# A change to a kernel

A Trainium2 kernel in raw Bass. Each change is traced through the code before it is run; then its result is given, and at the end why.

## The inputs

From the reference program:

~~~python
D_MODEL = 1024
BATCH = 1
SEQ = 256
DEPTH = 2
GRID_W = 64
CTX_LEN = 256
N_EVEN = (DEPTH + 1) // 2
N_ODD = DEPTH // 2
RMS_EPS = 1e-6
POOL_WIDTH = D_MODEL // 2
POOL_WINDOWS = (2, 4, 8, 16)
POOL_GROUP = POOL_WIDTH // len(POOL_WINDOWS)
HG_WIDTH = D_MODEL // 2
HG_HEAD_DIM = 128
HG_HEADS = HG_WIDTH // HG_HEAD_DIM
HG_CHUNK = 64
AB_IN = POOL_WIDTH + 5 * HG_WIDTH
AB_MIX = POOL_WIDTH + HG_WIDTH
ATT_HEAD_DIM = 128
ATT_HEADS = D_MODEL // ATT_HEAD_DIM
ATT_KV_HEADS = 2
ATT_GROUP = ATT_HEADS // ATT_KV_HEADS
ATT_IN = (ATT_HEADS + 2 * ATT_KV_HEADS) * ATT_HEAD_DIM
Q_BLOCK = 128
ROPE_THETA = 10000.0
FFN_HIDDEN = ((8 * D_MODEL + 3 * 256 - 1) // (3 * 256)) * 256
F32 = jnp.float32
CHUNK = 64
D_PLE = 256
N_EVEN_2 = (DEPTH + 1) // 2
N_ODD_2 = DEPTH // 2
D_FF = 2816
A_HEADS = 8
A_KV_HEADS = 2
A_GROUP = A_HEADS // A_KV_HEADS
A_HEAD_DIM = 64
A_WIDTH = A_HEADS * A_HEAD_DIM
A_KV_WIDTH = A_KV_HEADS * A_HEAD_DIM
A_WINDOW = 128
B_WIDTH = 512
B_BLOCKS = 8
def setup_inputs(seed=0):
    out = dict(first_inputs(seed))
    for name, value in second_inputs(seed + 1).items():
        if name != "x":
            out[name + "_2"] = value
    return out
def setup_inputs(seed=0):
    import zlib
    import numpy as np
    out = dict(_drawn_inputs(seed))
    spreads = {}
    factors = {'norm_g': 3.676,
     'hg_lower': 8.0,
     'hg_onorm_g': 8.0,
     'att_qnorm_g': 8.0,
     'att_knorm_g': 8.0,
     'ple_bg_2': 8.0,
     'a_sinks_2': 8.0,
     'b_conv_b_2': 4.898,
     'b_ba_2': 64.0,
     'b_bx_2': 45.448,
     'c_norm_g_2': 25.493}
    for name, (base, spread) in spreads.items():
        noise = np.random.default_rng([zlib.crc32(name.encode()), seed]).standard_normal(out[name].shape)
        drawn = base * np.exp(spread * noise) if base else spread * noise
        out[name] = jnp.asarray(drawn.astype(out[name].dtype))
    for name, factor in factors.items():
        out[name] = (out[name] * factor).astype(out[name].dtype)
    return out
~~~

## The kernel

This version passes the check below. Parts that the changes do not touch are left out, as marked.

~~~python
from contextlib import ExitStack
import numpy as np
import concourse.bass as bass
from concourse import mybir
F32 = mybir.dt.float32
F32R = mybir.dt.float32r
U8 = mybir.dt.uint8
ALU = mybir.AluOpType
ACT = mybir.ActivationFunctionType
AX = mybir.AxisListType
P = 128
D = 1024
DT = D // P
T = 256
T2 = 2 * T
CTX, LAT, BOTH = slice(0, T), slice(T, T2), slice(0, T2)
CHUNK_COLS = 2048
SLOTS = 6
# ... lines 19 to 28 left out
STAGES = [("ada_first", 8), ("mix0_in", 12), ("ada_rest", 40), ("mix0_out", 4), ("ffn0_lat", FF_CHUNKS), ("ffn0_ctx", FF_CHUNKS),
# ... lines 30 to 32 left out
START, _n = {}, 0
for _name, _count in STAGES:
    START[_name] = _n
# ... lines 36 to 38 left out
SMALL = {}
_at = 0
for _name, _width in [("cvec", 16), ("ada_b", 96), ("norm_g", 64), ("lower", 16), ("pool_scale", 4),
# ... lines 42 to 45 left out
    SMALL[_name] = slice(_at, _at + _width)
# ... lines 47 to 58 left out
    def mark(self, name, key=None, by=1):
        self.raised[name] = self.raised.get(name, 0) + by
        self.marks[name, key] = self.raised[name]
        return by
    def at(self, name, key=None):
        return 1 if self.counts is None else self.counts[name, key]
class Order:
    def __init__(self, sem):
        self.sem, self.n = sem, 0
    def step(self):
        self.n += 1
        return 1
def bc(ap, shape):
    return ap.broadcast_to(shape)
def build(nc, stream, small, xt, consts, masks, extra, out, counts=None, stop=None, dbg=None):
    with ExitStack() as stack:
        sb = lambda name, shape, dt=F32: stack.enter_context(nc.sbuf_tensor(name, shape, dt))
        S = Signals(nc, stack, counts)
        ARENA_COLS = 24832
        def same_place(name, shape):
            with nc.sbuf_tensor(name, shape, F32R) as rounded:
                return rounded
        RING_R = same_place("ring_r", [P, SLOTS, CHUNK_COLS])
        ring = sb("ring", [P, SLOTS, CHUNK_COLS])
        AR_R = same_place("AR_r", [P, ARENA_COLS])
        AR = sb("AR", [P, ARENA_COLS])
        X = sb("X", [P, DT, T2])
        H_R = same_place("H_r", [P, DT, T2])
        H = sb("H", [P, DT, T2])
        SQ_R = same_place("SQ_r", [P, DT, T2])
        SQ = sb("SQ", [P, DT, T2])
        RI = sb("RI", [P, T2])
# ... lines 91 to 97 stand in the diff
        TMP = sb("TMP", [P, 64])
        ZERO = sb("ZERO", [P, P])
        PS = stack.enter_context(nc.psum_tensor("PS", [P, 8, 512], F32))
        IDENT, ONES, ROPE, CAUSAL = (CO[:, i * P:(i + 1) * P] for i in range(4))
        sm = lambda name: SM[:, SMALL[name]]
        mod_of = lambda kind, k, s: GV[:, kind, k, s:s + 1]
        STREAM = {0: LAT, 1: CTX}
        arrived = [S[f"chunk_arrived_{i}"] for i in range(SLOTS)]
        multiplied = S["chunk_multiplied"]
        ffn_silu = S["ffn_silu"]
        ffn_hidden = S["ffn_hidden"]
        ffn_gated = S["ffn_gated"]
# ... lines 110 to 113 left out
        for name, count in STAGES:
            if name.startswith(("ffn", "ple")) or name in ("mix0_in", "mix2_in", "mix3_in"):
                SPLIT_BASE[name] = chunks
                chunks += 4 if name.startswith("ple") else count
        def arena(at, *shape, of=AR):
            n = int(np.prod(shape))
            assert at + n <= ARENA_COLS
            v = of[:, at:at + n]
            if len(shape) == 1:
                return v
            names = "abcd"[:len(shape)]
            return v.rearrange(f"p ({' '.join(names)}) -> p {' '.join(names)}",
# ... lines 126 to 131 stand in the diff
        G_HI, G_LO = (arena(18432 + 1024 * i, 2, 2, T, of=AR_R) for i in range(2))
        def need_chunk(eng, n):
            eng.wait_ge(arrived[n % SLOTS], 16 * (n // SLOTS + 1))
        def need_product(eng, n):
            eng.wait_ge(multiplied, n + 1)
        def pe_chunk_tokens_move(pe, n, x, cols, bank, width):
            need_chunk(pe, n)
            for j in range(2):
                o = PS[:, bank + j, 0:width] if width == T2 else PS[:, bank, j * T:(j + 1) * T]
                for k in range(DT):
                    ins = pe.matmul(o, ring[:, n % SLOTS, k * 256 + j * P:k * 256 + (j + 1) * P],
                                    x[:, k, cols], start=(k == 0), stop=(k == DT - 1))
            ins.then_inc(multiplied, 1)
        def pe_chunk_tokens_stay(pe, n, x, first, tiles, bank):
            need_chunk(pe, n)
            for t in range(tiles):
                for k in range(DT):
                    ins = pe.matmul(PS[:, bank + t // 2, (t % 2) * 256:(t % 2 + 1) * 256],
                                    x[:, k, first + t * P:first + (t + 1) * P],
                                    ring[:, n % SLOTS, k * 256:(k + 1) * 256],
                                    start=(k == 0), stop=(k == DT - 1))
            ins.then_inc(multiplied, 1)
        GROUPS = DT // 2
        pair = lambda q: slice(2 * q, 2 * q + 2)
        norm_bank = lambda cols: 7 if cols == LAT else 6
        def pe_norm(pe, tag, cols, bank=None):
            bank = norm_bank(cols) if bank is None else bank
            for k in range(DT):
                if k % 2 == 0:
                    pe.wait_ge(S["squares"], S.at("squares", (tag, k // 2)))
# ... lines 162 to 183 stand in the diff
                o = PS[:, bank, j * T:(j + 1) * T]
                for k in range(DT):
                    if i + j == 0 and k % 2 == 0:
                        pe.wait_ge(S["x_lo"], S.at("x_lo", (tag, k // 2)))
                    w = slice(k * 256 + j * P, k * 256 + (j + 1) * P)
                    w_hi, w_lo = W_HI[i % 3][:, w], RING_R[:, (START[tag] + i) % SLOTS, w]
                    pe.matmul(o, w_hi, X_HI[:, k, :], start=(k == 0), stop=False)
                    pe.matmul(o, w_hi, X_LO[:, k, :], start=False, stop=False)
                    ins = pe.matmul(o, w_lo, X_HI[:, k, :], start=False, stop=(k == DT - 1))
            ins.then_inc(multiplied, 1)
        def pe_chunk_split_wide(pe, i, bank, stay):
            pe.wait_ge(split_lo, SPLIT_BASE["mix0_in"] + i + 1)
            w_hi, w_lo = W_HI[i % 3], RING_R[:, (START["mix0_in"] + i) % SLOTS, :]
            for j in range(NCH if stay else 2):
                o = PS[:, bank + j // 2, (j % 2) * 256:(j % 2 + 1) * 256] if stay else PS[:, bank + j, :]
                for k in range(DT):
                    if i + j == 0 and k % 2 == 0:
                        pe.wait_ge(S["x_lo"], S.at("x_lo", ("mix0_in", 1, k // 2)))
                    w = slice(k * 256, (k + 1) * 256) if stay else slice(k * 256 + j * P, k * 256 + (j + 1) * P)
                    ts = slice(j * P, (j + 1) * P) if stay else BOTH
# ... lines 204 to 206 left out
            ins.then_inc(multiplied, 1)
        def pe_ffn(pe, tag, earlier=None):
            n0, c = START[tag], FFN_INDEX[tag]
# ... lines 210 to 212 left out
            def gate_up(d, i, r):
                for half in range(2):
                    n = n0 + i + half
                    need_split(r, i + half)
                    for j in range(2):
                        o = PS[:, 4 + 2 * d + half, j * T:(j + 1) * T]
                        for k in range(DT):
                            if i + half + j == 0 and k % 2 == 0:
                                pe.wait_ge(S["x_lo"], S.at("x_lo", (tag, k // 2)))
                            w = slice(k * 256 + j * P, k * 256 + (j + 1) * P)
                            w_hi, w_lo = W_HI[(i + half) % 3][:, w], RING_R[:, n % SLOTS, w]
# ... lines 224 to 226 left out
                    ins.then_inc(multiplied, 1)
            def down(d, i, last, r):
                n = n0 + i
                need_split(r, i)
                for f in range(2):
                    for m in range(DT):
                        o = PS[:, m // 2, (m % 2) * T:(m % 2 + 1) * T]
                        w = slice(f * D + m * P, f * D + (m + 1) * P)
                        w_hi, w_lo = W_HI[i % 3][:, w], RING_R[:, n % SLOTS, w]
# ... lines 236 to 238 left out
                ins.then_inc(multiplied, 1)
# ... lines 240 to 252 left out
        def sp_load(sp, n, i, wait, slot):
            if wait is not None:
                sp.wait_ge(multiplied, wait)
            src = stream[bass.ds(i, 1), :, :].rearrange("o p n -> p (o n)")
            sp.dma_start(ring[:, slot, :], src).then_inc(arrived[slot], 16)
        def sp_stream(sp, first, count, shift):
            n = first
            while n < first + count and (n < SLOTS or (first + count - n) % SLOTS or n % SLOTS):
                sp_load(sp, n, n - shift, n + 1 - SLOTS if n >= SLOTS else None, n % SLOTS)
                n += 1
            rounds = (first + count - n) // SLOTS
            if rounds:
                with sp.Fori(0, rounds) as r:
                    for j in range(SLOTS):
                        sp_load(sp, n + j, r * SLOTS + (n + j - shift), r * SLOTS + (n + j + 1 - SLOTS), j)
        def act_rinv(act, order, tag, cols, eps, bank=None):
            bank = norm_bank(cols) if bank is None else bank
            act.wait_ge(S["feature_sums"], S.at("feature_sums", tag))
            act.activation(RI[:, cols], PS[:, bank, 0:T], ACT.Ln, scale=1.0 / D, bias=EPS[:, eps:eps + 1]).then_inc(order.sem, order.step())
            act.wait_ge(order.sem, order.n)
            act.activation(RI[:, cols], RI[:, cols], ACT.Exp, scale=-0.5).then_inc(S["rinv"], S.mark("rinv", tag))
        def act_squares(act, tag, src, cols, after=None):
# ... lines 275 to 281 left out
        def act_round_output(act, tag, nxt, cols, gain, shift):
            for q in range(GROUPS):
                act.wait_ge(S["scaled"], S.at("scaled", (tag, q)))
                for k in (2 * q, 2 * q + 1):
                    ins = act.activation(X_HI[:, k, :], SQ[:, k, cols], ACT.Identity, scale=gain(k), bias=shift(k))
                    if k % 2:
                        ins.then_inc(S["x_hi"], S.mark("x_hi", (nxt, q)))
        def act_split_chunk(act, tag, i, r=0, turns=0):
            n = START[tag] + i
            act.wait_ge(arrived[n % SLOTS], turns * 16 + 16 * (n // SLOTS + 1))
            act.wait_ge(multiplied, r + (START[tag] + max(i - 2, 0)))
            act.activation(W_HI[i % 3], ring[:, n % SLOTS, :], ACT.Identity).then_inc(split_hi, 1)
        def dve_split_chunk(dve, tag, i, r=0):
            n = START[tag] + i
            dve.wait_ge(split_hi, r + (SPLIT_BASE[tag] + i + 1))
            dve.tensor_tensor(RING_R[:, n % SLOTS, :], ring[:, n % SLOTS, :], W_HI[i % 3], ALU.subtract).then_inc(split_lo, 1)
# ... lines 298 to 303 left out
        def act_split_input(act, tag, x, done, after=None):
            act.wait_ge(multiplied, START[tag] - done)
            for q in range(GROUPS):
                if after:
                    act.wait_ge(S[after[0]], S.at(after[0], (after[1], q)))
                act.activation(X_HI[:, pair(q), :], x[:, pair(q), :], ACT.Identity).then_inc(S["x_hi"], S.mark("x_hi", (tag, q)))
# ... lines 310 to 314 left out
        def act_ffn(act, order, tag, earlier=None):
            n0 = START[tag]
            def silu(it, r=0):
                act.wait_ge(multiplied, r + (n0 + max(3 * it - 1, 0) + 1))
                act.activation(GATE[:, it % 2, :], PS[:, 4 + 2 * (it % 2), :], ACT.Silu).then_inc(ffn_silu, 1)
# ... lines 320 to 322 left out
            act_table(act, order, ACT.Silu)
# ... lines 324 to 335 left out
        def dve_ffn(dve, tag):
            n0, g0 = START[tag], FFN_INDEX[tag] * FF_STEPS
            def gating(it, steps=0, r=0):
                d = it % 2
                dve.wait_ge(ffn_silu, steps + (g0 + it + 1))
                dve.wait_ge(multiplied, r + (n0 + (3 * it if it else 1) + 1))
                if it >= 2:
                    dve.wait_ge(multiplied, r + (n0 + 3 * it - 1))
# ... lines 344 to 352 left out
            def step(it, steps=0, r=0):
                dve_split_chunk(dve, tag, 3 * it + 2, r)
                gating(it, steps, r)
                for i in range(3 * it + 3, min(3 * it + 5, FF_CHUNKS)):
                    dve_split_chunk(dve, tag, i, r)
# ... lines 358 to 378 left out
        def dve_modulate(dve, order, tag, s, g, sh, nxt=None):
# ... lines 380 to 394 left out
        def take_modulation(dve, order, bank, lo, hi):
            dve.tensor_tensor(MOD[:, lo:hi, :], PS[:, bank, 0:2 * (hi - lo)].rearrange("p (a b) -> p a b", b=2),
                              bc(sm("ada_b")[:, lo:hi].unsqueeze(2), [P, hi - lo, 2]), ALU.add).then_inc(order.sem, order.step())
            dve.wait_ge(order.sem, order.n)
        def fold_modulation(dve, order, layer, kinds):
            ng = lambda i: bc(sm("norm_g")[:, layer * 32 + i * 8:layer * 32 + (i + 1) * 8].unsqueeze(2), [P, DT, 2])
# ... lines 401 to 424 left out
        SB = arena(16384 + 2304 + 1024 + 576, 2, T + 32)
        E2 = SQ[:, :, :].rearrange("p (s a) n -> p s (a n)", s=2)
        W2 = H[:, :, :].rearrange("p (s a) n -> p s (a n)", s=2)
        STEPS = [(lv, d) for lv in range(LEVELS) for d in range(2)]
        ORD = [[0, 1, 2, 3], [1, 0, 3, 2]]
        def halves(ap, lv, which):
            return ap.rearrange("p (n two h) -> p n two h", two=2, h=1 << lv)[:, :, which, :]
        def pe_mix0(pe):
            for i in range(12):
                if i >= 3:
                    pe.wait_ge(S[evac0(i - 3)[0]], S.at(*evac0(i - 3)))
# ... lines 436 to 442 stand in the diff
                    ins = pe.matmul(PS[:, 4 + h, c * P:(c + 1) * P], SQ[:, h, c * P:(c + 1) * P],
                                    Q[:, h, c * P:(c + 1) * P], start=True, stop=True)
            ins.then_inc(S["diag"], S.mark("diag"))
            for i, (lv, d) in enumerate(STEPS):
                pe.wait_ge(S["level_operands"], S.at("level_operands", i))
                if i == 0:
                    pe.wait_ge(S["diagonal_taken"], S.at("diagonal_taken"))
                if i >= 2:
                    pe.wait_ge(S["level_taken"], S.at("level_taken", i - 2))
                for h in range(HEADS):
                    for c in range(NCH):
                        o = h * T2 + c * P
                        w = W2[:, i % 2, o:o + P]
                        ins = pe.matmul(PS[:, 4 + 2 * (i % 2) + h // 2, (h % 2) * 256 + c * 64:(h % 2) * 256 + (c + 1) * 64],
# ... lines 457 to 463 stand in the diff
                    if d * 3 + j == 3:
                        pe.wait_ge(S["modulation_taken"], S.at("modulation_taken"))
                    if d * 3 + j >= 4:
                        pe.wait_ge(S["kt"], S.at("kt", (0, d * 3 + j - 4)))
                    for h in range(HEADS):
                        ins = pe.transpose(PS[:, d * 3 + j if d * 3 + j < 4 else d * 3 + j - 4, h * P:(h + 1) * P],
                                           E2[:, d, h * T2 + ORD[d][j] * P:h * T2 + (ORD[d][j] + 1) * P], IDENT)
                    ins.then_inc(S["kt_ready"], S.mark("kt_ready", (d, j)))
            for d in range(2):
                for j in range(3):
                    pe.wait_ge(S["kt"], S.at("kt", (d, j)))
# ... lines 475 to 493 left out
            for g in range(HEADS):
                pe.wait_ge(S["pooled"], S.at("pooled", g))
                ins = pe.matmul(PS[:, 4 + g % 2, :], sm("pool_w")[:, g * P:(g + 1) * P], U[:, g, :, 16:16 + T],
# ... lines 497 to 507 left out
            n0 = START["mix0_out"]
            pe.wait_ge(S["mixer_output"], S.at("mixer_output", 0))
            pe.wait_ge(S["pool_scaled"], S.at("pool_scaled", 3))
            for i in range(4):
                bank = 2 * (i % 4)
                pe_chunk_tokens_move(pe, n0 + i, CAT0, BOTH, bank, T2)
# ... lines 514 to 516 left out
        def act_mix0(act, order):
            n0 = START["mix0_in"]
# ... lines 519 to 522 left out
            act_split_first(act, "mix0_in")
            for s in (0, 1):
                for q in range(GROUPS):
                    act.wait_ge(S["normed"], S.at("normed", (("mix0", s), q)))
                    act.activation(SQ_R[:, pair(q), STREAM[s]], H[:, pair(q), STREAM[s]], ACT.Identity).then_inc(S["x_hi"], S.mark("x_hi", ("mix0_in", s, q)))
            act_table(act, order, ACT.Silu)
            for i in range(8):
                act_split_chunk(act, "mix0_in", i + 3)
                need_product(act, n0 + i)
                act.activation(dests[i], PS[:, 2 * (i % 3):2 * (i % 3) + 2, :], ACT.Silu if i < 4 else ACT.Sigmoid).then_inc(S["taken_scalar"], S.mark("taken_scalar", i))
            act_split_chunk(act, "mix0_in", 11)
            act_table(act, order, ACT.Ln)
# ... lines 535 to 543 stand in the diff
            for d in range(2):
                last = B2[:, d, :].rearrange("p (n c) -> p n c", c=P)[:, :, 0 if d else P - 1]
                act.activation(TMP[:, d * 16:(d + 1) * 16], last, ACT.Exp).then_inc(S["exp_last"], S.mark("exp_last", d))
            for d in range(2):
                act.wait_ge(S["key_exponents"], S.at("key_exponents", d))
                act.activation(E2[:, d, :], E2[:, d, :], ACT.Exp).then_inc(S["key_decay"], S.mark("key_decay", d))
            for d in range(2):
                for j in range(3):
                    act.wait_ge(S["kt_ready"], S.at("kt_ready", (d, j)))
                    b = d * 3 + j if d * 3 + j < 4 else d * 3 + j - 4
                    act.activation(KT[:, d, j, :], PS[:, b, :], ACT.Identity).then_inc(S["kt"], S.mark("kt", (d, j)))
            for h in range(HEADS):
                act.wait_ge(S["mixed"], S.at("mixed", h))
                act.activation(SQ[:, h, :], PS[:, h, :], ACT.Square).then_inc(S["o_squares"], S.mark("o_squares", h))
            for g in range(HEADS):
                act.wait_ge(S["pool_out"], S.at("pool_out", g))
                act.activation(CAT0[:, g, :], PS[:, 4 + g % 2, :], ACT.Identity, scale=sm("pool_scale")[:, g:g + 1]).then_inc(S["pool_scaled"], S.mark("pool_scaled", g))
# ... lines 561 to 566 left out
        def dve_mix0(dve, order):
            n0 = START["mix0_in"]
            for i in range(3, 11):
                dve_split_chunk(dve, "mix0_in", i)
            for i in range(8, 12):
                need_product(dve, n0 + i)
# ... lines 573 to 611 left out
            ident4 = bc(IDENT.unsqueeze(1), [P, NCH, P])
# ... lines 613 to 625 left out
                                              .rearrange("p (n h) -> p n h", h=1 << lv))
                    if h < HEADS - 1:
                        ins.then_inc(order.sem, order.step())
                ins.then_inc(S["level_taken"], S.mark("level_taken", i))
            qf = Q.rearrange("p a b -> p (a b)")
            for i, (lv, d) in enumerate(STEPS):
                dve.wait_ge(S["level_decay"], S.at("level_decay", i))
                if i >= 2:
                    dve.wait_ge(S["level_products"], S.at("level_products", i - 2))
                e, w = E2[:, i % 2, :], W2[:, i % 2, :]
                dve.tensor_tensor(halves(w, lv, d), halves(e, lv, d), halves(K2[:, d, :], lv, d), ALU.mult).then_inc(order.sem, order.step())
                dve.tensor_tensor(halves(w, lv, 1 - d), halves(e, lv, 1 - d), halves(qf, lv, 1 - d), ALU.mult).then_inc(S["level_operands"], S.mark("level_operands", i))
# ... lines 638 to 644 stand in the diff
                dve.wait_ge(S["key_decay"], S.at("key_decay", d))
                dve.tensor_tensor(E2[:, d, :], E2[:, d, :], K2[:, d, :], ALU.mult).then_inc(S["khat"], S.mark("khat", d))
            for d in range(2):
                dve.wait_ge(S["exp_b"], S.at("exp_b", d))
                ins = dve.tensor_tensor(W2[:, d, :], W2[:, d, :], qf, ALU.mult)
                if d == 0:
                    ins.then_inc(order.sem, order.step())
            ins.then_inc(S["qhat"], S.mark("qhat"))
            for d in range(2):
                dve.wait_ge(S["exp_last"], S.at("exp_last", d))
                for j in range(3):
# ... lines 656 to 658 left out
                    else:
                        dve.wait_ge(S["state"], S.at("state", (d, j - 1)))
                        for h in range(HEADS):
                            hs = slice(h * P, (h + 1) * P)
# ... lines 663 to 668 left out
            for h in range(HEADS):
                dve.wait_ge(S["o_rinv"], S.at("o_rinv", h))
                dve.scalar_tensor_tensor(out=SQ[:, 4 + h, :], in0=PS[:, h, :], scalar=sm("onorm"), in1=SQ[:, 4 + h, :],
# ... lines 672 to 677 left out
            for i in range(4):
                need_product(dve, START["mix0_out"] + i)
# ... lines 680 to 739 left out
        def pe_mix1(pe):
            n0 = START["mix1_in"]
# ... lines 742 to 766 left out
            def values(i):
# ... lines 768 to 771 left out
                for st in range(NCH):
                    ins = pe.transpose(PS[:, 5 + i % 2, st * P:(st + 1) * P], PR[:, i % PROB_BUFS, st * P:(st + 1) * P], IDENT)
# ... lines 774 to 794 left out
            for i in range(4):
                pe_chunk_tokens_move(pe, START["mix1_out"] + i, CAT1, slice(0, T), i, T)
        def act_mix1(act, order):
            n0 = START["mix1_in"]
            need_product(act, n0)
            act.activation(KR[:, :, :], PS[:, 0:2, :], ACT.Identity).then_inc(order.sem, order.step())
            act.activation(SQ[:, 0:2, :], PS[:, 0:2, :], ACT.Square).then_inc(S["head_squares"], S.mark("head_squares", 0))
            for i in range(2, 6):
                need_product(act, n0 + i)
                act.activation(QR[:, 2 * i - 4:2 * i - 2, :].rearrange("p a b -> p (a b)"), PS[:, i + 2, :], ACT.Identity).then_inc(order.sem, order.step())
# ... lines 805 to 819 left out
            for i in range(UNITS):
# ... lines 821 to 824 left out
                act.activation(PT[:, h % 2, :, tt * P:(tt + 1) * P], PS[:, 5 + i % 2, :].rearrange("p (s t) -> p s t", t=P),
                                      ACT.Identity).then_inc(S["probs_turned"], S.mark("probs_turned", i))
                if i + AHEAD < UNITS:
                    exps(i + AHEAD)
        def dve_mix1(dve, order):
            n0 = START["mix1_in"]
            need_product(dve, n0 + 1)
            dve.tensor_copy(VV[:, :, :], PS[:, 2:4, :].rearrange("p b (t n) -> p (b t) n", t=2)).then_inc(S["values_taken"], S.mark("values_taken"))
            for u in range(5):
# ... lines 834 to 836 left out
                dve.scalar_tensor_tensor(out=x, in0=x, scalar=sm("knorm" if u == 0 else "qnorm"), in1=r,
# ... lines 838 to 878 left out
        ln_gain = lambda g: lambda k: sm("ln_g")[:, g * 8 + k:g * 8 + k + 1]
        ln_shift = lambda g: lambda k: sm("ln_b")[:, g * 8 + k:g * 8 + k + 1]
        def act_layernorm(act, order, tag, g, nxt=None):
# ... lines 882 to 887 left out
        def dve_layernorm(dve, order, tag, coef, g, nxt=None):
# ... lines 889 to 904 left out
        def pe_ple(pe, l):
            n0 = START[f"ple{l}"]
            for i in range(4):
                pe_chunk_split(pe, f"ple{l}", i, i)
            need_chunk(pe, n0 + 4)
            pe.wait_ge(S["emb_loaded"], S.at("emb_loaded", l))
            for m in range(DT):
                for k in range(2):
                    ins = pe.matmul(PS[:, 4 + m // 2, (m % 2) * T:(m % 2 + 1) * T],
                                    ring[:, (n0 + 4) % SLOTS, k * D + m * P:k * D + (m + 1) * P], PEMB[:, l - 2, k, :],
                                    start=(k == 0), stop=(k == 1))
            ins.then_inc(multiplied, 1)
        def act_ple(act, order, l):
            act_split_chunk(act, f"ple{l}", 3)
            for m in range(DT):
                need_product(act, START[f"ple{l}"] + m // 2)
                b = (l - 2) * 8 + m
                act.activation(SQ[:, m, LAT], ACC[:, m, :], ACT.Sigmoid, bias=sm("ple_bg")[:, b:b + 1]).then_inc(S["ple_gate"], S.mark("ple_gate", (l, m)))
        def dve_ple(dve, order, l):
            dve_split_chunk(dve, f"ple{l}", 3)
            need_product(dve, START[f"ple{l}"] + 4)
# ... lines 926 to 951 left out
        def pe_mix2(pe):
            n0 = START["mix2_in"]
            pe.wait_ge(split_lo, SPLIT_BASE["mix2_in"] + 1)
            pe.wait_ge(S["x_lo"], S.at("x_lo", ("mix2_in", GROUPS - 1)))
            w = lambda k, j: slice(k * 256 + j * P, k * 256 + (j + 1) * P)
            w_hi, w_lo = W_HI[0], RING_R[:, n0 % SLOTS, :]
# ... lines 958 to 962 left out
            for t in range(2):
                o, ts = PS[:, 0, T + t * P:T + (t + 1) * P], slice(t * P, (t + 1) * P)
# ... lines 965 to 968 left out
            ins.then_inc(multiplied, 1)
# ... lines 970 to 989 left out
            for h in range(WH):
# ... lines 991 to 993 left out
                for c in range(3):
                    ins = pe.transpose(PS[:, SCORE_BANKS[h % 4], c * P:(c + 1) * P], SC[:, h, c * P:(c + 1) * P], IDENT)
# ... lines 996 to 1008 left out
            for i in range(4):
                pe_chunk_tokens_move(pe, START["mix2_out"] + i, CAT2, slice(0, T), i, T)
        def act_mix2(act, order):
            n0 = START["mix2_in"]
            act_split_chunk(act, "mix2_in", 3)
            need_product(act, n0)
            act.activation(KV, PS[:, 0, :], ACT.Identity).then_inc(S["kv_taken"], S.mark("kv_taken"))
            for i in range(2):
                act_split_chunk(act, "mix2_in", 4 + i)
                need_product(act, n0 + 1 + i)
                act.activation(flat(QW[:, 2 * i:2 * i + 2, :]), PS[:, 1 + i, :], ACT.Identity).then_inc(S["queries_taken"], S.mark("queries_taken", i))
            act_split_chunk(act, "mix2_in", 6)
            for i in range(2):
                need_product(act, n0 + 5 + i)
# ... lines 1023 to 1037 left out
            for g, (dst, bias) in enumerate(((GR, "b_ba"), (GI, "b_bx"))):
                for i in range(4):
                    ins = act.activation(dst[:, i, :], PS[:, 3 + 2 * g + i // 2, (i % 2) * T:(i % 2 + 1) * T], ACT.Sigmoid,
                                         bias=sm(bias)[:, i:i + 1])
# ... lines 1042 to 1048 left out
            for h in range(WH):
                act.wait_ge(S["wturn"], S.at("wturn", h))
                act.activation(PTW[:, h, :], PS[:, SCORE_BANKS[h % 4], 0:KEYS], ACT.Identity).then_inc(S["wturned"], S.mark("wturned", h))
            act.wait_ge(S["one_less_a2"], S.at("one_less_a2"))
            act.activation(TH, TH, ACT.Sqrt).then_inc(S["root"], S.mark("root"))
        def dve_mix2(dve, order):
            n0 = START["mix2_in"]
            dve.tensor_scalar(SPL[:, 0, :], sm("b_lam"), -1.0, 0.0, ALU.mult, ALU.max).then_inc(order.sem, order.step())
            dve.wait_ge(order.sem, order.n)
            dve.tensor_scalar(SPL[:, 2, :], sm("b_lam"), 0.0, None, ALU.min).then_inc(order.sem, order.step())
            dve.wait_ge(order.sem, order.n)
            dve.tensor_scalar(SPL[:, 3, :], sm("b_lam"), 0.0, None, ALU.max).then_inc(order.sem, order.step())
# ... lines 1061 to 1064 left out
            for i in range(4):
                if i % 2 == 0:
                    need_product(dve, n0 + 3 + i // 2)
                x = PS[:, 3 + i // 2, (i % 2) * T:(i % 2 + 1) * T]
                tap = lambda j: sm("b_conv")[:, j * 4 + i:j * 4 + i + 1]
                dve.tensor_scalar(BX[:, i, :], x, tap(3), sm("conv_b")[:, i:i + 1], ALU.mult, ALU.add).then_inc(order.sem, order.step())
# ... lines 1071 to 1089 left out
            sink = bc(sm("sinks").unsqueeze(2), [P, WH, 2])
# ... lines 1091 to 1153 left out
        def unit(i):
            return i // 4, slice((i % 4) * P, (i % 4 + 1) * P)
        def pe_mix3(pe):
            n0 = START["mix3_in"]
            for j in range(2):
                for k in range(DT):
                    ins = pe.matmul(PS[0:DH, 7, j * T:(j + 1) * T], sm("w_ba")[:, k * 16 + j * 8:k * 16 + (j + 1) * 8], X[:, k, LAT],
# ... lines 1161 to 1167 left out
            for c in range(2):
                for j, src in enumerate((GROW, BROW, W8[0:DH, 0, :])):
                    ins = pe.transpose(PS[:, 7, (3 * c + j) * DH:(3 * c + j + 1) * DH], src[:, c * P:(c + 1) * P], IDENT[0:DH, 0:DH])
# ... lines 1171 to 1179 left out
            for i in range(8):
# ... lines 1181 to 1187 left out
                for u in range(4 * g, 4 * g + 4):
                    ins = pe.transpose(PS[:, 2 + g, unit(u)[1]], src[:, u // 2, (u % 2) * P:(u % 2 + 1) * P], IDENT)
                ins.then_inc(S["side_turned"], S.mark("side_turned", i))
            for h in range(DH):
# ... lines 1192 to 1194 left out
                pe.matmul(PS[:, 6 + h % 2, :], bc(IDENT[0:DH, h:h + 1], [DH, P]), ROWS[0:DH, :, :], start=True, stop=True).then_inc(S["row_spread"], S.mark("row_spread", h))
                if h >= 2:
                    pe.wait_ge(S["kk_taken"], S.at("kk_taken", h - 2))
                for c in range(2):
                    cs = slice(c * P, (c + 1) * P)
                    pe.matmul(PS[:, h % 2, cs], KD3[:, h, cs], KD3[:, h, cs], start=True, stop=True)
                for c in range(2):
                    cs = slice(c * P, (c + 1) * P)
# ... lines 1203 to 1206 left out
            for lv in range(LV3):
                for g in range(4):
# ... lines 1209 to 1213 left out
                    for u in range(4 * g, 4 * g + 4):
                        us = unit(u)[1]
                        ins = pe.matmul(PS[:, g % 2, us], CT[:, g, us], XI[:, g, us] if lv else IDENT, start=True, stop=True)
# ... lines 1217 to 1231 left out
            for c in range(2):
                for q in range(2):
                    hs = range(4 * q, 4 * q + 4)
                    col = lambda h: slice((h % 4) * P, (h % 4 + 1) * P)
# ... lines 1236 to 1248 left out
                for q in range(2):
                    hs = range(4 * q, 4 * q + 4)
                    col = lambda h: slice((h % 4) * P, (h % 4 + 1) * P)
# ... lines 1252 to 1267 left out
            for i in range(4):
                pe_chunk_tokens_move(pe, START["mix3_out"] + i, OD, slice(0, T), i, T)
        def act_mix3(act, order):
            n0 = START["mix3_in"]
            act.wait_ge(S["logits"], S.at("logits"))
            act.activation(BROW, PS[0:DH, 7, 0:T], ACT.Sigmoid).then_inc(S["beta3"], S.mark("beta3"))
            act.activation(W8[0:DH, 1, :], PS[0:DH, 7, T:T2], ACT.Identity, bias=sm("dt_bias")[0:DH, :]).then_inc(order.sem, order.step())
# ... lines 1275 to 1281 left out
            act.activation(NA[:, 0:1], sm("a_log")[0:DH, :], ACT.Exp).then_inc(S["decay_rate"], S.mark("decay_rate"))
            act.wait_ge(S["left3"], S.at("left3"))
            act.activation(W8[0:DH, 0, :], W8[0:DH, 0, :], ACT.Exp).then_inc(S["rows3"], S.mark("rows3"))
            for i in range(12):
# ... lines 1286 to 1288 left out
                act.activation(x, x, ACT.Silu).then_inc(S["conv_silu"], S.mark("conv_silu", i))
            act_split_chunk(act, "mix3_in", 15)
            for i in range(12, 16):
                need_product(act, n0 + i)
                act.activation(flat(ZS[:, 2 * i - 24:2 * i - 22, :]), PS[:, i % 6, :], ACT.Silu).then_inc(S["z_taken"], S.mark("z_taken", i))
# ... lines 1294 to 1300 left out
            for i in range(4, 8):
                act.wait_ge(S["side_turned"], S.at("side_turned", i))
                g = i - 4
                for u in range(4 * g, 4 * g + 4):
                    ins = act.activation(KDEC[:, u, :], PS[:, 2 + g, unit(u)[1]], ACT.Identity,
# ... lines 1306 to 1314 left out
            for lv in range(LV3):
                for g in range(4):
# ... lines 1317 to 1319 left out
                    act.activation(ZT[:, g, :], PS[:, g % 2, :], ACT.Identity).then_inc(S["product_taken"], S.mark("product_taken", (lv, g)))
            for c in range(2):
                for q in range(2):
# ... lines 1323 to 1325 left out
                    act.activation(RV[:, 1, q * 512:(q + 1) * 512], PS[:, 2 + q, :], ACT.Identity).then_inc(S["new_values_taken"], S.mark("new_values_taken", (c, q)))
# ... lines 1327 to 1342 left out
        def dve_mix3(dve, order):
            n0 = START["mix3_in"]
# ... lines 1345 to 1354 left out
            for c in range(2):
                cs = slice(c * P, (c + 1) * P)
# ... lines 1357 to 1361 left out
            for i in range(12):
                need_product(dve, n0 + i)
                for t in range(2):
                    m = 2 * i + t
                    x = PS[:, i % 6, t * T:(t + 1) * T]
                    tap = lambda j: sm("c_conv")[:, j * 24 + m:j * 24 + m + 1]
                    dve.tensor_scalar(QKV[:, m, :], x, tap(3), None, ALU.mult).then_inc(order.sem, order.step())
                for j in (2, 1, 0):
                    dve.wait_ge(order.sem, order.n)
                    for t in range(2):
                        m, lag = 2 * i + t, 3 - j
                        x = PS[:, i % 6, t * T:(t + 1) * T]
                        ins = dve.scalar_tensor_tensor(out=QKV[:, m, lag:], in0=x[:, 0:T - lag], scalar=sm("c_conv")[:, j * 24 + m:j * 24 + m + 1],
# ... lines 1375 to 1424 left out
            ident4 = bc(IDENT.unsqueeze(1), [P, 4, P])
# ... lines 1426 to 1455 left out
            for u in range(4):
                dve.wait_ge(S["o_rinv"], S.at("o_rinv", ("delta", u)))
                o = OD[:, 2 * u:2 * u + 2, :]
                dve.scalar_tensor_tensor(out=flat(o), in0=PS[:, 4 + u, :], scalar=sm("c_norm"), in1=SQ[:, 4 + u, :],
# ... lines 1460 to 1469 left out
        LASTUSE = START[AFTER[stop or "layer3"]] + dict(STAGES)[AFTER[stop or "layer3"]]
        go = lambda part: stop is None or PARTS.index(part) <= PARTS.index(stop)
        def dve_rest(dve, order):
# ... lines 1473 to 1486 left out
            for l in (2, 3):
# ... lines 1488 to 1492 left out
                need_product(dve, START[f"ffn{2 * l - 2}"] + FF_CHUNKS - 1)
# ... lines 1494 to 1497 left out
                need_product(dve, START[f"mix{l}_out"] + 3)
# ... lines 1499 to 1503 left out
                need_product(dve, START[f"ffn{2 * l - 1}"] + FF_CHUNKS - 1)
# ... lines 1505 to 1507 left out
        def _(sp):
            sp.dma_start(SM[:, :], small).then_inc(S["small_loaded"], S.mark("small_loaded", by=16))
            sp.dma_start(CO[:, :], consts).then_inc(S["consts_loaded"], S.mark("consts_loaded", by=16))
            sp.dma_start(X[:, :, :], xt).then_inc(S["x_loaded"], S.mark("x_loaded", by=16))
            again = START["ffn0_ctx"]
            sp_stream(sp, 0, SLOTS, 0)
            sp.dma_start(MASKS, masks).then_inc(S["masks_loaded"], S.mark("masks_loaded", by=16))
            sp.dma_start(INVC.rearrange("p a b -> p (a b)"), extra["invc"]).then_inc(S["counts_loaded"], S.mark("counts_loaded", by=16))
            sp_stream(sp, SLOTS, min(LASTUSE, again) - SLOTS, 0)
            if LASTUSE > again:
                sp_stream(sp, again, LASTUSE - again, FF_CHUNKS)
            sp.wait_ge(S["finished"], S.at("finished"))
            if stop:
                sp.dma_start(out, X[:, :, :]).then_inc(S["stored"], S.mark("stored", by=16))
            else:
                sp.dma_start(out, X[:, :, LAT]).then_inc(S["stored"], S.mark("stored", by=16))
            sp.wait_ge(S["stored"], S.at("stored"))
        @block.tensor
        def _(pe):
            pe.wait_ge(S["consts_loaded"], S.at("consts_loaded"))
# ... lines 1528 to 1536 stand in the diff
            if stop == "mix0":
                return
            for s in (0, 1):
                pe_norm(pe, ("ffn0_pre", s), STREAM[s])
            pe_ffn(pe, "ffn0_lat")
            pe_ffn(pe, "ffn0_ctx", "ffn0_lat")
            pe_norm(pe, "ffn0_ctx", CTX)
            if not go("mix1"):
                return
            for s in (0, 1):
                pe_norm(pe, ("mix1", s), STREAM[s])
# ... lines 1548 to 1570 left out
            pe_layernorm(pe, "ffn4")
            if not go("mix3"):
                return
            pe.wait_ge(S["ln_out"], S.at("ln_out", ("ffn4", GROUPS - 1)))
            pe_mix3(pe)
            pe_layernorm(pe, "mix3")
            if not go("layer3"):
                return
            pe_ffn(pe, "ffn5")
            pe_layernorm(pe, "ffn5")
            pe_ple(pe, 3)
        @block.scalar
# ... lines 1583 to 1589 stand in the diff
            for s in (0, 1):
# ... lines 1591 to 1596 stand in the diff
                act_squares(act, ("mix0_post", s), Y0[:, :, STREAM[s]], STREAM[s])
            for s in (0, 1):
                act_rinv(act, order, ("mix0_post", s), STREAM[s], 0)
            if stop == "mix0":
                return
            act_split_first(act, "ffn0_lat")
            for s in (0, 1):
                act_squares(act, ("ffn0_pre", s), X[:, :, STREAM[s]], STREAM[s], ("residual", ("mix0_post", s)))
            for s in (0, 1):
                act_rinv(act, order, ("ffn0_pre", s), STREAM[s], 0)
            act_round_output(act, ("ffn0_pre", 0), "ffn0_lat", LAT, lambda k: mod_of(G_FFN, k, 0), lambda k: mod_of(SH_FFN, k, 0))
            act_ffn(act, order, "ffn0_lat")
# ... lines 1609 to 1612 left out
            need_product(act, START["ffn0_ctx"] + FF_CHUNKS - 1)
# ... lines 1614 to 1622 left out
            need_product(act, START["mix1_out"] + 3)
# ... lines 1624 to 1632 left out
            need_product(act, START["ffn1_lat"] + FF_CHUNKS - 1)
# ... lines 1634 to 1641 left out
                act_layernorm(act, order, f"ffn{2 * l - 2}", 3 * (l - 2), f"mix{l}_in" if go(f"mix{l}") else None)
                if not go(f"mix{l}"):
                    return
                (act_mix2 if l == 2 else act_mix3)(act, order)
                nxt = f"ffn{2 * l - 1}" if go(f"layer{l}") else None
                act_layernorm(act, order, f"mix{l}", 3 * (l - 2) + 1, nxt)
                if not go(f"layer{l}"):
                    return
                act_ffn(act, order, f"ffn{2 * l - 1}")
                act_layernorm(act, order, f"ffn{2 * l - 1}", 3 * (l - 2) + 2, f"ple{l}")
                act_ple(act, order, l)
        @block.vector
# ... lines 1654 to 1659 stand in the diff
            lo = sm("lower").rearrange("p (r n) -> p r n", r=2)
            dve.tensor_tensor(TMP[:, 48:56], lo[:, 0, :], lo[:, 1, :], ALU.max).then_inc(order.sem, order.step())
            dve.wait_ge(order.sem, order.n)
            dve.tensor_tensor(TMP[:, 32:40], lo[:, 0, :], TMP[:, 48:56], ALU.subtract).then_inc(order.sem, order.step())
            dve.tensor_tensor(TMP[:, 40:48], lo[:, 1, :], TMP[:, 48:56], ALU.subtract).then_inc(S["lower_max"], S.mark("lower_max"))
            dve.wait_ge(S["lower_exp"], S.at("lower_exp"))
            dve.tensor_tensor(TMP[:, 48:56], TMP[:, 32:40], TMP[:, 40:48], ALU.add).then_inc(order.sem, order.step())
            dve.wait_ge(order.sem, order.n)
            dve.reciprocal(TMP[:, 48:56], TMP[:, 48:56]).then_inc(order.sem, order.step())
            dve.wait_ge(order.sem, order.n)
            dve.tensor_tensor(TMP[:, 32:40], TMP[:, 32:40], TMP[:, 48:56], ALU.mult).then_inc(order.sem, order.step())
# ... lines 1671 to 1677 stand in the diff
                dve_modulate(dve, order, ("mix0", s), s, G_MIX, SH_MIX)
            dve_split_chunk(dve, "mix0_in", 0)
            for s in (0, 1):
                for q in range(GROUPS):
                    dve.wait_ge(S["x_hi"], S.at("x_hi", ("mix0_in", s, q)))
                    at = H_R[:, pair(q), STREAM[s]], H[:, pair(q), STREAM[s]], SQ_R[:, pair(q), STREAM[s]]
                    dve.tensor_tensor(*at, ALU.subtract).then_inc(S["x_lo"], S.mark("x_lo", ("mix0_in", s, q)))
            for i in (1, 2):
                dve_split_chunk(dve, "mix0_in", i)
            dve.wait_ge(S["masks_ready"], S.at("masks_ready"))
            dve.wait_ge(S["consts_loaded"], S.at("consts_loaded"))
# ... lines 1689 to 1746 left out
    order = [g[0], u[0]]
# ... lines 1748 to 1779 left out
    for half, (at, keys) in enumerate(((0, P), (P, T))):
# ... lines 1781 to 1791 left out
def lay_out(inputs):
# ... lines 1793 to 1800 left out
    parts["ada_first"], parts["ada_rest"] = ada[:8], ada[8:]
# ... lines 1802 to 1822 left out
    put = lambda name, a: small.__setitem__((slice(0, a.shape[0]), SMALL[name]), a.reshape(a.shape[0], -1))
    put("cvec", np.moveaxis(tiles(np.stack([g["c"][0], g["c_ctx"]])), 1, 2))
# ... lines 1825 to 1869 left out
~~~

## The check

Each version is built for the chip and then run in the instruction-level simulator with its race detector on. The run must end, and the outputs must be finite and agree with the reference within bounds. A version can fail by a data race, a semaphore race, a deadlock, NaN or inf, wrong values, a read of memory that it has not written, or a refusal by the build. The simulator fills memory that was never written with NaN and refuses most reads of bytes that still belong to an earlier tile.

## Change 1, to the kernel above

~~~diff
--- before.py
+++ after.py
@@ -91,7 +91,7 @@
         SM = sb("SM", [P, SMALL_COLS])
         CO = sb("CO", [P, 4 * P])
         M8 = sb("M8", [P, 2 * LEVELS * 256], U8)
-        CS = sb("CS", [P, DT, 2])
+        SEL = sb("SEL", [P, 2])
         MOD = sb("MOD", [P, 96, 2])
         GV = sb("GV", [P, 12, DT, 2])
         EPS = sb("EPS", [P, 3])
@@ -126,6 +126,8 @@
                                **{c: s for c, s in zip(names, shape)})
         MASKS = H.rearrange("p a b -> p (a b)")[:, 0:2 * LEVELS * 256]
         GATE = arena(22784, 2, 512)
+        MODROW = arena(21760, 2, 512)
+        CS = arena(22784, DT, 32)
         HIDDEN = arena(23808, 2, 2 * T)
         W_HI = [arena(at, CHUNK_COLS, of=AR_R) for at in (8192, 10240, 14336)]
         X_HI, X_LO = (arena(at, DT, T, of=AR_R) for at in (12288, 16384))
@@ -162,22 +164,35 @@
                 ins = pe.matmul(PS[:, bank, 0:T], ONES, SQ[:, k, cols], start=(k == 0), stop=(k == DT - 1))
             ins.then_inc(S["feature_sums"], S.mark("feature_sums", tag))
         ADA_GROUPS, ADA_FIRST = 24, 4
+        ada_bank = lambda g: g % 3
         EARLY_GROUPS = range(ADA_FIRST, ADA_FIRST + 6)
         ada_at = lambda i: EARLY_GROUPS.stop + (ADA_GROUPS - EARLY_GROUPS.stop) * i // (2 * LEVELS)
         LEVEL_GROUPS = [range(ada_at(i), ada_at(i + 1)) for i in range(2 * LEVELS)]
-        def ada_chunk(g, c):
-            return (START["ada_first"] + 2 * g if g < ADA_FIRST else START["ada_rest"] + 2 * (g - ADA_FIRST)) + c
-        def pe_ada(pe, g):
+        def pe_ada_rows(pe, g):
+            for c in range(2):
+                n = START["ada_first"] + 2 * g if g < ADA_FIRST else START["ada_rest"] + 2 * (g - ADA_FIRST)
+                n += c
+                need_chunk(pe, n)
+                if g >= 3 and c == 0:
+                    pe.wait_ge(S["ada_taken"], S.at("ada_taken", g - 3))
+                for k in range(DT):
+                    strip = slice(32 * (k % 4), 32 * (k % 4) + 32)
+                    ins = pe.matmul(PS[strip, ada_bank(g), c * T:(c + 1) * T], CS[:, k, :], ring[:, n % SLOTS, k * 256:(k + 1) * 256],
+                                    start=(k < 4), stop=(k >= 4), tile_position=(0, 32 * (k % 4)))
+                ins.then_inc(multiplied, 1)
+        def pe_ada_turn(pe, g):
+            pe.wait_ge(S["ada_taken"], S.at("ada_taken", g))
             bank, at = (5, 8 * g) if g < ADA_FIRST else (3, 8 * (g - ADA_FIRST))
-            for c in range(2):
-                n = ada_chunk(g, c)
-                need_chunk(pe, n)
-                for j in range(2):
-                    o = PS[:, bank, at + 2 * (2 * c + j):at + 2 * (2 * c + j + 1)]
-                    for k in range(DT):
-                        ins = pe.matmul(o, ring[:, n % SLOTS, k * 256 + j * P:k * 256 + (j + 1) * P], CS[:, k, :],
-                                        start=(k == 0), stop=(k == DT - 1))
-                ins.then_inc(multiplied, 1)
+            for j in range(4):
+                ins = pe.matmul(PS[:, bank, at + 2 * j:at + 2 * j + 2], MODROW[:, g % 2, j * P:(j + 1) * P], SEL[:, :],
+                                start=True, stop=True)
+            ins.then_inc(S["ada_turned"], S.mark("ada_turned", g))
+        def act_ada(act, g):
+            n = START["ada_first"] + 2 * g if g < ADA_FIRST else START["ada_rest"] + 2 * (g - ADA_FIRST)
+            need_product(act, n + 1)
+            if g >= 2:
+                act.wait_ge(S["ada_turned"], S.at("ada_turned", g - 2))
+            act.activation(MODROW[:, g % 2, :], PS[:, ada_bank(g), :], ACT.Identity).then_inc(S["ada_taken"], S.mark("ada_taken", g))
         def pe_chunk_split(pe, tag, i, bank):
             pe.wait_ge(split_lo, SPLIT_BASE[tag] + i + 1)
             for j in range(2):
@@ -436,7 +451,9 @@
                 pe_chunk_split_wide(pe, i, 2 * (i % 3), i in (8, 9))
             pe.wait_ge(S["taken_vector"], S.at("taken_vector", 11))
             for g in EARLY_GROUPS:
-                pe_ada(pe, g)
+                pe_ada_rows(pe, g)
+                if g > ADA_FIRST:
+                    pe_ada_turn(pe, g - 1)
             pe.wait_ge(S["k_sum"], S.at("k_sum"))
             for h in range(HEADS):
                 for c in range(NCH):
@@ -457,7 +474,9 @@
                                         w, halves(w, lv, 1 - d), start=True, stop=True)
                 ins.then_inc(S["level_products"], S.mark("level_products", i))
                 for g in LEVEL_GROUPS[i]:
-                    pe_ada(pe, g)
+                    pe_ada_rows(pe, g)
+                    pe_ada_turn(pe, g - 1)
+            pe_ada_turn(pe, ADA_GROUPS - 1)
             for d in range(2):
                 for j in range(3):
                     pe.wait_ge(S["khat"], S.at("khat", d))
@@ -535,9 +554,15 @@
             for d in range(2):
                 act.wait_ge(S["forget"], S.at("forget", d))
                 act.activation(B2[:, d, :], E2[:, d, :], ACT.Ln).then_inc(S["log_forget"], S.mark("log_forget", d))
+            for g in EARLY_GROUPS:
+                act_ada(act, g)
             for i, (lv, d) in enumerate(STEPS):
                 act.wait_ge(S["level_exponents"], S.at("level_exponents", i))
                 act.activation(E2[:, i % 2, :], E2[:, i % 2, :], ACT.Exp).then_inc(S["level_decay"], S.mark("level_decay", i))
+                for g in LEVEL_GROUPS[i - 1] if i else ():
+                    act_ada(act, g)
+            for g in LEVEL_GROUPS[-1]:
+                act_ada(act, g)
             act.wait_ge(S["level_products"], S.at("level_products", len(STEPS) - 1))
             for d in range(2):
                 act.activation(W2[:, d, :], B2[:, d, :], ACT.Exp).then_inc(S["exp_b"], S.mark("exp_b", d))
@@ -638,7 +663,7 @@
                 if i >= 1:
                     take(i - 1)
             take(len(STEPS) - 1)
-            need_product(dve, ada_chunk(ADA_GROUPS - 1, 1))
+            dve.wait_ge(S["ada_turned"], S.at("ada_turned", ADA_GROUPS - 1))
             take_modulation(dve, order, 3, 16, 96)
             dve.memset(TMP[:, 60:61], 0.0).then_inc(S["modulation_taken"], S.mark("modulation_taken"))
             for d in range(2):
@@ -1528,9 +1553,13 @@
             for s in (0, 1):
                 pe_norm(pe, ("mix0", s), STREAM[s])
             pe.wait_ge(S["cond_silu"], S.at("cond_silu"))
+            pe.wait_ge(S["selector"], S.at("selector", 3))
             pe.wait_ge(S["zeros"], S.at("zeros"))
             for g in range(ADA_FIRST):
-                pe_ada(pe, g)
+                pe_ada_rows(pe, g)
+                if g:
+                    pe_ada_turn(pe, g - 1)
+            pe_ada_turn(pe, ADA_FIRST - 1)
             pe_mix0(pe)
             for s in (0, 1):
                 pe_norm(pe, ("mix0_post", s), STREAM[s])
@@ -1583,7 +1612,8 @@
         def _(act):
             order = Order(S["scalar_order"])
             act.wait_ge(S["small_loaded"], S.at("small_loaded"))
-            act.activation(CS[:, :, :], sm("cvec").rearrange("p (k s) -> p k s", s=2), ACT.Silu).then_inc(S["cond_silu"], S.mark("cond_silu"))
+            act.wait_ge(S["strips_cleared"], S.at("strips_cleared"))
+            act.activation(CS[:, :, 0:2], sm("cvec").rearrange("p (k s) -> p k s", s=2), ACT.Silu).then_inc(S["cond_silu"], S.mark("cond_silu"))
             act.wait_ge(S["lower_max"], S.at("lower_max"))
             act.activation(TMP[:, 32:48], TMP[:, 32:48], ACT.Exp).then_inc(S["lower_exp"], S.mark("lower_exp"))
             act.wait_ge(S["x_loaded"], S.at("x_loaded"))
@@ -1591,6 +1621,8 @@
                 act_squares(act, ("mix0", s), X[:, :, STREAM[s]], STREAM[s])
             for s in (0, 1):
                 act_rinv(act, order, ("mix0", s), STREAM[s], 0)
+            for g in range(ADA_FIRST):
+                act_ada(act, g)
             act_mix0(act, order)
             act.wait_ge(S["taken_out0"], S.at("taken_out0", 3))
             for s in (0, 1):
@@ -1654,6 +1686,13 @@
         def _(dve):
             order = Order(S["vector_order"])
             dve.memset(ZERO[:, :], 0.0).then_inc(S["zeros"], S.mark("zeros"))
+            dve.memset(CS[:, :, :], 0.0).then_inc(S["strips_cleared"], S.mark("strips_cleared"))
+            dve.memset(SEL[:, :], 0.0).then_inc(order.sem, order.step())
+            dve.wait_ge(S["consts_loaded"], S.at("consts_loaded"))
+            dve.wait_ge(order.sem, order.n)
+            for q in range(4):
+                strip = slice(32 * q, 32 * q + 2)
+                dve.tensor_copy(SEL[strip, :], IDENT[strip, strip]).then_inc(S["selector"], S.mark("selector", q))
             for i, v in enumerate((RMS_EPS, LN_EPS / ALPHA2, 1.0)):
                 dve.memset(EPS[:, i:i + 1], v).then_inc(order.sem, order.step())
             dve.wait_ge(S["small_loaded"], S.at("small_loaded"))
@@ -1671,7 +1710,7 @@
             dve.tensor_tensor(TMP[:, 40:48], TMP[:, 40:48], TMP[:, 48:56], ALU.mult).then_inc(order.sem, order.step())
             dve.wait_ge(S["masks_loaded"], S.at("masks_loaded"))
             dve.tensor_copy(M8[:, :], MASKS).then_inc(S["masks_ready"], S.mark("masks_ready"))
-            need_product(dve, ada_chunk(ADA_FIRST - 1, 1))
+            dve.wait_ge(S["ada_turned"], S.at("ada_turned", ADA_FIRST - 1))
             take_modulation(dve, order, 5, 0, 16)
             fold_modulation(dve, order, 0, (G_MIX, SH_MIX))
             for s in (0, 1):
~~~

### Trace

1. The diff in order.
 - SBUF tensor `CS` [P, 8, 2] goes and `SEL` [P, 2] comes.
 - `MODROW` takes arena columns 21760 to 22784 and `CS` takes 22784 to 23040, inside `GATE`.
 - `pe_ada` is split into `pe_ada_rows` (banks 0 to 2), `act_ada` (PSUM to `MODROW`) and `pe_ada_turn` (bank 5 or 3), with semaphores `ada_taken` and `ada_turned`.
 - `pe_mix0` calls them in the early and level loops.
 - `act_mix0` gains the copies after the logs and between the level exps.
 - Vector waits on `ada_turned` 23 instead of a chunk's product.
 - The tensor prologue waits on `selector` and runs groups 0 to 3.
 - Scalar waits on `strips_cleared` and copies groups 0 to 3.
 - Vector clears `CS`, builds `SEL`, and waits on `ada_turned` 3.

2. Space. `CS` loses 16 columns and `SEL` adds 2, so, leaving out any allocation rounding, SBUF shrinks by 56 bytes per partition. The arena keeps 24832 columns; 8 x 32 = 256 and 2 x 512 = 1024 both fit.

3. Who writes `CS` before the matmuls? `dve.memset(CS[:, :, :], 0.0)` raises `strips_cleared`; scalar waits on it, writes `CS[:, :, 0:2]`, and raises `cond_silu`, on which the tensor engine waits. All 32 columns are finite and columns 2 to 31 are zero.

4. `SEL`: the memset raises the vector order semaphore, and `dve.wait_ge(order.sem, order.n)` follows with `consts_loaded`. Copy q writes rows 32q and 32q+1 from `IDENT[strip, strip]`, a 2x2 identity. The four copies count 1 to 4 and the tensor engine waits for the fourth. One engine raises the semaphore, so no other increment can meet that wait.

5. Arithmetic of the rows. For k the output is `PS[32q:32q+32, bank, c*256:(c+1)*256]` with q = k % 4, `CS[:, k, :]` stationary (K=128, M=32) and 256 moving columns. Strip q receives k=q with start and k=q+4 without. Do four open groups in one bank clear each other? The Trainium skill's PSUM page says the zero region is one bank by the quadrants written, and groups in different quadrants are independent. At c=1, k=0 clears the bits of the c=0 columns too, but those sums are finished and their data stays. The tile position matches the output's start partition, and column tiles may share a bank; row tiles are all at 0.

6. Does the turn restore the old layout? Output [128, 2] = `MODROW[:, g % 2, j*P:(j+1)*P]` transposed times `SEL`: for stream s it adds rows 32q+s over the four q, which is the full sum over k. The old column was `at + 2*(2c + j)`; the new `at + 2*j` with j from 0 to 3 covers the same order, since c=1 fills row columns 256 to 511. Group 23 ends at column 160, the 2 x 80 that `take_modulation` reads in bank 3.

7. Prologue by hand. Tensor: rows 0 (bank 0), rows 1 (bank 1), turn 0, rows 2 (bank 2), turn 1, rows 3 (bank 0 after `ada_taken` 0), turn 2, turn 3. Scalar: copy 0 waits for multiplied 2; copy 1 for 4; copy 2 for 6 and `ada_turned` 0; copy 3 for 8 and `ada_turned` 1. Each wait names something already reachable. Scalar reaches the copies after the two `act_rinv` calls, whose sums `pe_norm` issued earlier. The norm banks 6 and 7 are apart from 0, 1, 2 and 5.

8. Chunk 8 (`mix0_in` 0) then writes banks 0 and 1. Turn 3 waited for `ada_taken` 3, and scalar is in order, so all reads of banks 0 to 2 have ended. Bank 5 is overwritten by `mix0_in` 2, after the `x_lo` wait, which follows the modulation taken by vector on its own queue.

9. Early groups: rows 4 to 9 use banks 1, 2, 0, 1, 2, 0. Could an evacuation of `mix0_in` still read those? Chunk 9 uses bank 0, chunk 10 banks 2 and 3. The wait on `taken_vector` 11 follows the four vector evacuations; chunks 6 and 7 were waited for as `evac0(i - 3)` before chunks 9 and 10. Closed.

10. Could the early loop deadlock? Turn 4 needs `ada_taken` 4, which scalar gives after both `forget` waits and the logs. `forget` comes from vector lines left out. If they waited for `diag` first, a cycle would form, but `k_sum` precedes `diag`, and the printed lines that take the diagonal begin after the left-out block at `ident4`. Nothing printed makes `forget` depend on `diag`.

11. Levels. With level strides up to half of 128, 14 steps carry groups 10 to 23, one each. Step 0: product 0, rows 10 (needs `ada_taken` 7), turn 9 (early copy, already issued before decay 0). Step 5: rows 15, turn 14; scalar copies 14 in its iteration 5 after decay 5, and product 5 itself needed decay 5. Copy 14 needs rows 14 (step 4) and `ada_turned` 12 (step 3). Step 13: rows 23, turn 22; then scalar's trailing copy of 23 and the final turn 23. No wait points forward.

12. Banks in the levels: products use 4 to 7, rows 0 to 2, turns 3. A row group reuses its bank only after `ada_taken` g-3; `MODROW` slot g % 2 is rewritten only after `ada_turned` g-2. The later `kt` transposes overwrite bank 0 after turn 23, hence after the last scalar read, and bank 3 after `modulation_taken`.

13. Vector's final wait, `ada_turned` 23, is a count of 24 raised by the tensor engine alone. Its increment is attached to the last matmul, and the Trainium skill's TensorE page has matmuls completing in program order, so the earlier turns in bank 3 are in as well.

14. Do the arena columns collide? `SB` ends at 20864, `G_LO` at 20480, and `HIDDEN` starts at 23808. `GATE` is first written in `act_ffn`, long after the last `CS` read. The placement of several mix0 tensors is left out, so 21760 to 23040 cannot be fully cleared; nothing printed in mix0 lies there.

15. Weighing. Layout, counts and bank reuse close. The riskiest new access is scalar's read of banks 0 to 2 against the next row group, closed by `pe.wait_ge(S["ada_taken"], S.at("ada_taken", g - 3))`. What remains is the unseen arena placement and the unseen order of `forget`. The forecast is a pass.

Verdict before the run: it passes the check (chance of passing: 80 in 100).

### Result

The version passed the check. It also gave the right result on a Trainium2 chip.

## Why change 1 passed

A near version was refused by the build:

~~~text
AssertionError: ran out of SBUF while allocating tensor ZERO (dt.float32[128, 128]); need 512B, have 256B (base=229088, top=229344)
  line 1903, in kernel: counts = program(_bacc.Bacc("TRN2", target_bir_lowering=False, num_devices=1), arrays, shape)
  line 1896, in program: marks = build(nc, aps["stream"], aps["small"], aps["xt"], aps["consts"], aps["masks"], extra, out, counts, stop)
  line 100, in build: ZERO = sb("ZERO", [P, P])
  line 75, in <lambda>: sb = lambda name, shape, dt=F32: stack.enter_context(nc.sbuf_tensor(name, shape, dt))
~~~

From that version to this one:

~~~diff
--- before.py
+++ after.py
@@ -92,5 +92,4 @@
         CO = sb("CO", [P, 4 * P])
         M8 = sb("M8", [P, 2 * LEVELS * 256], U8)
-        CS = sb("CS", [P, DT, 32])
         SEL = sb("SEL", [P, 2])
         MOD = sb("MOD", [P, 96, 2])
@@ -129,4 +128,5 @@
         GATE = arena(22784, 2, 512)
         MODROW = arena(21760, 2, 512)
+        CS = arena(22784, DT, 32)
         HIDDEN = arena(23808, 2, 2 * T)
         W_HI = [arena(at, CHUNK_COLS, of=AR_R) for at in (8192, 10240, 14336)]
~~~

The tightest resource is SBUF. `CS` must now hold 32 columns per k, so that each 32-partition strip gets a full stationary operand: 8 x 32 floats, 1024 bytes per partition, against 64 in the kernel before the change.

The near version asked for it separately with `sb("CS", [P, DT, 32])`. Its build stopped at `ZERO`, which needs 512 bytes where 256 were left. The only difference is that `sb` line against `CS = arena(22784, DT, 32)`. Leaving out any allocation rounding, dropping the separate tensor turns 256 free bytes into 1280, and `ZERO` fits. The deciding rule comes from the message: the allocator refuses a tensor larger than what remains.

The arena line must also not harm its neighbours. `CS` takes columns 22784 to 23040, inside `GATE` (22784 to 23808), and `MODROW` ends exactly at 22784. `CS` is last read by `pe_ada_rows` for group 23, in mix0, and the only printed write to `GATE` is in `act_ffn`, later. The offsets of several other mix0 tensors are left out, so the printed lines cannot show their distance from `CS` and `MODROW`; the checked run reported no race or wrong value there, and the chip run gave the right result.

The trace in hindsight. The forecast was right. Step 2 decided the space question: columns alone give 64 bytes removed and 8 added, a net 56 saved, and 256 and 1024 arena columns fit. Step 14 adds the later use of `GATE`.

Step 9 is false in "Chunk 9 uses bank 0": it is a stay chunk with NCH = 4, so `PS[:, bank + j // 2, ...]` writes banks 0 and 1. Its conclusion survives, because the `taken_vector` 11 wait follows the vector evacuations of chunks 8 to 11.

Step 10 rested on left-out vector lines for `forget`, step 11 on an unprinted LEVELS (14 steps), and step 14 on unseen mix0 offsets. The passing run settles the deadlock doubt and shows no harmful overlap in the run made.

To carry over. When a change widens an operand that had its own SBUF tensor, add its new bytes to a nearly full allocation; if it moves into a shared arena instead, check that its last read is ordered before the next write of every buffer that shares its columns, and its first write after their earlier uses.
